# A change to a kernel

A Trainium2 kernel in Tile. Each change is traced through the code before it is run; then its result is given, and at the end why.

## The inputs

From the reference program:

~~~python
D_MODEL = 1024
BATCH = 1
SEQ = 1024
DEPTH = 1
HEAD_DIM = 64
N_MIXERS = 4
GROUP_W = D_MODEL // N_MIXERS
GROUP_HEADS = GROUP_W // HEAD_DIM
CONV_K = 31
GLA_DK = HEAD_DIM // 2
GLA_RANK = 16
GLA_TAU = 16.0
GLA_CHUNK = 64
DIL_PAIRS = ((128, 1), (512, 4), (2048, 16))
DIL_BLOCK = 128
ROPE_THETA = 10000.0
SGU_CHUNK = 128
D_FF = 2816
FFN_CONV_K = 3
EPS = 1e-6
NEG_INF = -1e30
IN_WIDTHS = (
    GROUP_W, GROUP_W,
    GROUP_HEADS * GLA_DK, GROUP_HEADS * GLA_DK,
    GROUP_W, GROUP_W, GLA_RANK,
    GROUP_W, GROUP_W, GROUP_W,
    GROUP_W, GROUP_W,
)
N_IN = sum(IN_WIDTHS)
kernel_name = 'hybrid_four_mixer_block'
_first_inputs = setup_inputs
_narrow_inputs = setup_inputs
~~~

The reference program's inputs, by name, type and shape:

~~~text
x: float32 [1, 1024, 1024]
c: float32 [1, 1024]
ada_w: float32 [1, 1024, 6144]
ada_b: float32 [1, 6144]
ln1_g: float32 [1, 1024]
w_in: float32 [1, 1024, 2576]
conv_w: float32 [1, 31, 256]
conv_b: float32 [1, 256]
cln_g: float32 [1, 256]
cln_b: float32 [1, 256]
gla_w2: float32 [1, 16, 128]
gla_b: float32 [1, 128]
gla_norm_g: float32 [1, 64]
sgu_ln_g: float32 [1, 256]
sgu_ln_b: float32 [1, 256]
sgu_w: float32 [1, 4, 128, 128]
sgu_b: float32 [1, 4, 128]
w_out: float32 [1, 1024, 1024]
ln2_g: float32 [1, 1024]
ffn_up: float32 [1, 1024, 5632]
ffn_conv_w: float32 [1, 3, 5632]
ffn_conv_b: float32 [1, 5632]
ffn_down: float32 [1, 2816, 1024]
lnf_g: float32 [1024]
~~~

## The kernel

This version passes the check below. Parts that the changes do not touch are left out, as marked.

~~~python
from contextlib import ExitStack, contextmanager, nullcontext
import concourse.bass as bass
from concourse import mybir
from concourse._compat import with_exitstack
from concourse.masks import make_identity
F32 = mybir.dt.float32
F32R = mybir.dt.float32r
I32 = mybir.dt.int32
AF = mybir.ActivationFunctionType
ALU = mybir.AluOpType
AX = mybir.AxisListType
P = 128
D = 1024
S = 1024
KT = D // P
NT = S // P
DFF = 2816
FT = DFF // P
CONV_K = 31
EPS = 1e-6
N_M = 15
N_K2 = 5
ADA_1 = ((0,), (1,), (2, 3), (4, 5), (6, 7))
C_AV, C_AG = 0, 256
C_BQ, C_BK, C_BV, C_BG = 512, 640, 768, 1024
C_CQ, C_CK, C_CV = 1296, 1552, 1808
C_DU, C_DV = 2064, 2320
FEAT_COLS = (C_AG + P, C_CQ, C_CK, C_CQ + P, C_CK + P, C_BQ, C_BK)
TOK_COLS = (C_DV, C_DU, C_CV, C_BV)
O_C, O_L1, O_L2, O_CG, O_CB, O_VB, O_GB, O_SB, O_AB = 0, 8, 16, 24, 26, 28, 30, 31, 35
O_CW = 83
O_FW = O_CW + 62
O_FB = O_FW + 132
N_COL = O_FB + 44
@with_exitstack
def trunk(ctx, tc, x, cols, ada_1, ada_2, ada_b, w_a, w_feat, w_tok, w_glr, gla_w2, gla_norm_g,
          sgu_ln_g, sgu_ln_b, sgu_wt, w_out, ffn_up, ffn_down, lnf_g,
          rope_cos, rope_sin, dil_mask, gla_mask, head_mask, out):
    nc = tc.nc
    ve, ac, gp, pe, sy = nc.vector, nc.scalar, nc.gpsimd, nc.tensor, nc.sync
    cst = ctx.enter_context(tc.tile_pool(name="cst", bufs=1))
    big = ctx.enter_context(tc.tile_pool(name="big", bufs=1))
    def t_h(dt=F32R):
        return big.tile([P, 512], dt, tag="h", name="h_t", bufs=32)
    def t_x(dt=F32):
        return big.tile([P, 1024], dt, tag="x1", name="x1_t", bufs=8)
    def t_wf():
        return big.tile([P, 1088], F32, tag="wf", name="wf_t", bufs=2)
    def t_wh():
        return big.tile([P, 1088], F32R, tag="wh", name="wh_t", bufs=4)
    def split(dst_h, dst_l, src, eng):
        ac.copy(dst_h, src)
        eng.tensor_tensor(dst_l, src, dst_h.bitcast(F32), op=ALU.subtract)
    def rsqrt(dst, ss, shape, scale, pool):
        v = pool.tile(shape, F32, tag="rs_v", name="rs_v", bufs=2)
        t = pool.tile(shape, F32, tag="rs_t", name="rs_t", bufs=2)
        ve.tensor_scalar(v, ss, scale, EPS, op0=ALU.mult, op1=ALU.add)
        ve.tensor_scalar(dst.bitcast(I32), v.bitcast(I32), -0.5, 1597463007.0, op0=ALU.mult, op1=ALU.add)
        for _ in range(3):
            ve.tensor_tensor(t, dst, dst, op=ALU.mult)
            ve.scalar_tensor_tensor(t, t, -0.5, v, op0=ALU.mult, op1=ALU.mult)
            ve.scalar_tensor_tensor(dst, t, 1.5, dst, op0=ALU.add, op1=ALU.mult)
    def load_split(src, n, eng=None):
        f = t_wf()
        sy.dma_start(f[:, :n], src)
        h, l = t_wh(), t_wh()
        split(h[:, :n], l[:, :n], f[:, :n], eng or gp)
        return h, l
    def mm3(ps, lh, ll, rh, rl, first, last):
        pe.matmul(ps, ll, rh, start=first, stop=False)
        pe.matmul(ps, lh, rl, start=False, stop=False)
        return pe.matmul(ps, lh, rh, start=False, stop=last)
    def half(g):
        return slice(g * 512, (g + 1) * 512)
    ms = cst.tile([P, NT], F32, name="ms")
    rr = cst.tile([P, NT], F32, name="rr")
    adab1 = cst.tile([P, 2, KT], F32, name="adab1")
    ident = cst.tile([P, P], F32, name="ident")
    make_identity(nc, ident)
    ones = cst.tile([P, P], F32, name="ones")
    gp.memset(ones, 1.0)
    col = cst.tile([P, 384], F32, name="col")
    sy.dma_start(col[:, :N_COL], cols)
    def cc(o, n=1):
        return col[:, o:o + n]
    cond = cst.tile([P, KT], F32, name="cond")
    dec = cst.tile([P, 16], F32, name="dec")
    mod = cst.tile([P, 5, KT], F32, name="mod")
    active = []
    def spawn(g):
        active.append(g)
    def step():
        for g in list(active):
            if next(g, 0) == 0:
                active.remove(g)
    def weave(main, *bgs):
        credit = [0.0] * len(bgs)
        for _ in main:
            for n, (g, rate) in enumerate(bgs):
                credit[n] += rate
                while credit[n] >= 1:
                    credit[n] -= 1
                    next(g, 0)
            step()
    def flush(*gens):
        for g in gens:
            for _ in g:
                step()
        while active:
            step()
    class Weights:
        def __init__(self, srcs):
            self.srcs, self.nd, self.f, self.ready, self.debt = srcs, 0, [], [], 0
        def dma(self):
            if self.nd < len(self.srcs):
                src, n = self.srcs[self.nd]
                f = t_wf()
                sy.dma_start(f[:, :n], src)
                self.f.append((f, n))
                self.nd += 1
        def split(self):
            if not self.f:
                self.dma()
            if self.f:
                f, n = self.f.pop(0)
                h, l = t_wh(), t_wh()
                split(h[:, :n], l[:, :n], f[:, :n], gp)
                self.ready.append((h, l))
                self.dma()
        def get(self):
            if not self.ready:
                self.split()
                self.debt += 1
            return self.ready.pop(0)
        def refill(self):
            yield 1
            if self.debt:
                self.debt -= 1
            else:
                self.split()
    ph1 = ExitStack()
    c1 = ph1.enter_context(tc.tile_pool(name="c1", bufs=1))
    sm1 = ph1.enter_context(tc.tile_pool(name="sm1", bufs=2))
    m1 = ph1.enter_context(tc.tile_pool(name="m1", bufs=1))
    ps1 = ph1.enter_context(tc.tile_pool(name="ps1", bufs=1, space=bass.MemoryType.PSUM))
    def t_m(dt=F32):
        return m1.tile([P, 1024], dt, tag="m", name="m_t", bufs=N_M)
    def p_s():
        return ps1.tile([P, 512], F32, tag="s", name="s_ps", bufs=8)
    def x_load(i):
        sy.dma_start(xt[i], x[i * P:(i + 1) * P, :])
    g1b = c1.tile([P, 1024], F32, name="g1b")
    xt = [t_x() for _ in range(NT)]
    ada_t = {}
    SQ = ((1, 2), (1, 3))
    PM = (4, 0, 0, 0, 0)
    def ada_load(p):
        ada_t[p] = []
        ts = ADA_1[p]
        for q in range(2 * len(ts)):
            f = (t_x() if ts[0] > 3 and q % 2 else t_m())
            sy.dma_start(f, ada_1[2 * ts[0] + q])
            ada_t[p].append(f.rearrange("p (k n) -> p k n", k=4 // len(ts)))
    def ada_block(p, k):
        nk = 4 // len(ADA_1[p])
        return ada_t[p][k // nk][:, k % nk, :]
    def ada_mac(p):
        acc = accs[p] = sm1.tile([P, 512], F32, tag="k2", name="acc1", bufs=N_K2)[:, :256 * len(ADA_1[p])]
        for k in range(PM[p], KT):
            if k == PM[p]:
                r = ve.tensor_scalar(acc, ada_block(p, k), cond[:, k:k + 1], None, op0=ALU.mult)
            else:
                r = ve.scalar_tensor_tensor(acc, ada_block(p, k), cond[:, k:k + 1], acc, op0=ALU.mult, op1=ALU.add)
        mac_last[:] = [r.ins]
    W1 = Weights([(w_a[k], 1024) for k in range(4)] + [(w_feat[FEAT_COLS.index(C_AG + P)], 1024)]
                 + [(w_feat[1], 1024), (w_feat[2], 1024), (w_tok[2, 0], 1024), (w_tok[2, 1], 1024), (w_feat[3], 1024), (w_feat[4], 1024)]
                 + [(w_glr[0], 1088), (w_glr[1], 1088), (w_tok[3, 0], 1024), (w_tok[3, 1], 1024), (w_feat[5], 1024), (w_feat[6], 1024)]
                 + [(w_tok[0, 0], 1024), (w_tok[0, 1], 1024), (w_tok[1, 0], 1024), (w_tok[1, 1], 1024)])
    for i in range(4):
        x_load(i)
    ada_load(0)
    W1.dma()
    ada_load(1)
    for i in range(4, 8):
        x_load(i)
    ada_load(2)
    ac.activation(cond, cc(O_C, 8), AF.Silu)
    ve.tensor_scalar(adab1[:, 0, :], cc(O_AB + 8, 8), 1.0, None, op0=ALU.add)
    ve.tensor_scalar(adab1[:, 1, :], cc(O_AB + 32, 8), 1.0, None, op0=ALU.add)
    def row_scale(tiles, g, outs, pool, on_ac=()):
        rsqrt(rr[:, 4 * g:4 * g + 4], ms[:, 4 * g:4 * g + 4], [P, 4], 1.0 / D, pool)
        for i in range(4):
            r = rr[:, 4 * g + i:4 * g + i + 1]
            if i in on_ac:
                ac.mul(outs[i], tiles[4 * g + i], r)
            else:
                scaled = ve.tensor_scalar(outs[i], tiles[4 * g + i], r, None, op0=ALU.mult)
        return scaled.ins
    @contextmanager
    def after(*ins):
        with ExitStack() as st:
            for i in ins:
                st.enter_context(tc.issue_after(i))
            yield
    def norm_T(rows, k, ps_tile):
        tp = ps_tile()
        for j in range(4):
            pe.transpose(tp[:, j * P:(j + 1) * P], rows[j][:, k * P:(k + 1) * P], ident)
        return tp
    xrT = [t_m() for _ in range(KT)]
    def norm1(g, behind=None):
        xr = xt[4 * g:4 * g + 4]
        for i in range(4):
            m = ms[:, 4 * g + i:4 * g + i + 1]
            if (g, i) in SQ:
                parts = sm1.tile([P, 2], F32, tag="sq2", name="sq2")
                junk = sm1.tile([P, 512], F32, tag="k2", name="junk", bufs=N_K2)
# ... lines 218 to 221 left out
            else:
                with tc.issue_after(behind) if behind else nullcontext():
                    ac.activation(g1b, xr[i], AF.Square, accum_out=m)
        return row_scale(xt, g, xr, sm1, (1, 3))
    def norm1_T(g, ks):
        for k in ks:
            tp = norm_T(xt[4 * g:4 * g + 4], k, p_s)
            (ve.tensor_copy if k in (3, 7) else ac.copy)(xrT[k][:, half(g)], tp)
    hH = [[None, None] for _ in range(KT)]
# ... lines 231 to 233 left out
    def ada_sum(p):
        for n in range(2 * len(ADA_1[p])):
            c = 2 * ADA_1[p][0] + n
            cs = slice(n * P, (n + 1) * P)
            ms_ = [(ada_block(p, k)[:, cs], cond[:, k:k + 1]) for k in range(PM[p])]
            if p in accs:
                ms_.append((accs[p][:, cs], ones[:, 0:1]))
            for i, (w, v) in enumerate(ms_):
                r = pe.matmul(sum_ps[:, c:c + 1], w, v, start=i == 0, stop=i == len(ms_) - 1)
        return r.ins
    def ada_mod(p):
        t0, n = ADA_1[p][0], len(ADA_1[p])
        tp, ks = sum_ps[:, 2 * t0:2 * (t0 + n)], slice(t0, t0 + n)
        ve.tensor_tensor(mod[:, 1, ks], tp[:, 0:n], cc(O_AB + t0, n), op=ALU.add)
        ve.tensor_tensor(mod[:, 0, ks], tp[:, n:2 * n], adab1[:, 0, ks], op=ALU.add)
        ve.tensor_tensor(mod[:, 0, ks], mod[:, 0, ks], cc(O_L1 + t0, n), op=ALU.mult)
    def modulate(ks, g):
        for k in ks:
            hf = xrT[k][:, half(g)]
            hH[k][g], hL[k][g] = t_h(), t_h()
            r = ac.activation(hH[k][g], hf, AF.Identity, bias=mod[:, 1, k:k + 1], scale=mod[:, 0, k:k + 1])
            if g:
                ve.tensor_scalar(hf, hf, mod[:, 0, k:k + 1], mod[:, 1, k:k + 1], op0=ALU.mult, op1=ALU.add)
            else:
                r = ac.activation(hf, hf, AF.Identity, bias=mod[:, 1, k:k + 1], scale=mod[:, 0, k:k + 1])
            gp.tensor_tensor(hL[k][g], hf, hH[k][g].bitcast(F32), op=ALU.subtract)
        return r
    def first(wk, ks, g):
        for k in ks:
            for n in range(3):
                for ft in range(4 - g):
                    cs = slice((k % 2) * 512 + ft * P, (k % 2) * 512 + (ft + 1) * P)
                    r = pe.matmul(a_ps[ft][g], wk[n == 1][:, cs], hL[k][g] if n == 2 else hH[k][g],
                                  start=k == 0 and n == 0, stop=k == KT - 1 and n == 2)
        return r.ins
    sum_ps = p_s()
    ve.memset(sum_ps, 0.0)
    scaled = norm1(0)
    norm1_T(0, range(2))
    with after(scaled):
        ada_mac(0)
        W1.split()
        with after(*mac_last):
            ada_mac(1)
    ada_sum(0)
    wk = W1.get()
    ada_mod(0)
    r0 = modulate(ADA_1[0], 0).ins
    a_ps = [[p_s(), None] for _ in range(4)]
    with after(ada_sum(1)):
# ... lines 284 to 289 left out
    for p in range(1, len(ADA_1)):
# ... lines 291 to 304 left out
        rounded = modulate(ks, 1)
        with tc.issue_after(rounded.ins):
            W1.split()
        if p + 1 < len(ADA_1):
            with after(*mac_last) if p > 1 else after(scaled):
                ada_mac(p + 1)
            ada_sum(p + 1)
        first(wk, ks, 1)
    W1.split()
    def proj_feat(done, halves=(0, 1)):
        wh, wl = W1.get()
# ... lines 316 to 369 left out
    def chain(*gens):
        for g in gens:
            yield from g
# ... lines 373 to 378 left out
    def gate(t, g, val, gt):
        ac.activation(hA[t][:, half(g)], gt, AF.Sigmoid)
        yield 1
        ve.tensor_tensor(hA[t][:, half(g)], val, hA[t][:, half(g)], op=ALU.mult)
# ... lines 383 to 397 left out
    def conv_norm():
        for g in range(2):
            mv = sm1.tile([P, 4, 2], F32, tag="mvD", name="mvA", bufs=2)
            rs = sm1.tile([P, 4], F32, tag="rsD", name="rsA", bufs=2)
            tk = t_m()
            for i in range(0, 4, 2):
# ... lines 404 to 410 left out
                for n in range(2):
                    st = sm1.tile([P, 6], F32, tag="bn", name="bn", bufs=2)
# ... lines 413 to 416 left out
            for i in range(4):
                tv = tk[:, i * 256:(i + 1) * 256]
                ve.tensor_scalar(tv, tv, mv[:, i, 0:1], rs[:, i:i + 1], op0=ALU.subtract, op1=ALU.mult)
            yield 1
            for t in range(2):
# ... lines 422 to 424 left out
                yield 1
                ac.activation(yA[t][:, half(g)], tp, AF.Identity, bias=cc(O_CB + t), scale=cc(O_CG + t))
    def silus():
        for t in range(2):
            ac.activation(yA[t], yA[t], AF.Silu)
            oT[t] = yA[t]
            have.update(((t, 0), (t, 1)))
        for i in range(2):
            ac.activation(sg[i], sg[i], AF.Silu)
            v3 = sg[i].rearrange("p (a e) -> p a e", e=64)
            gp.tensor_tensor(v3, v3, ngb.unsqueeze(1).broadcast_to([P, 16, 64]), op=ALU.mult)
            yield 1
        have.add("sg")
# ... lines 438 to 446 left out
    gp.affine_select(out=wT, in_=wT, pattern=[[0, 4], [1, P]], compare_op=ALU.is_ge, fill=0.0, base=0, channel_multiplier=-1)
    vD, uD = [], []
    def d_v(b, ps):
# ... lines 450 to 458 left out
        mv = sm1.tile([P, 4, 2], F32, tag="mvD", name="mvD", bufs=2)
        rs = sm1.tile([P, 4], F32, tag="rsD", name="rsD", bufs=2)
        for i in range(4):
            st = sm1.tile([P, 6], F32, tag="bn", name="bn", bufs=2)
# ... lines 463 to 465 left out
        for i in range(4):
            vv = v[:, i * 256:(i + 1) * 256]
            ve.tensor_scalar(vv, vv, mv[:, i, 0:1], rs[:, i:i + 1], op0=ALU.subtract, op1=ALU.mult)
        yield 1
        v3 = v.rearrange("p (i n) -> p i n", i=4)
        gp.tensor_tensor(v3, v3, lgb[:, 0:1, :].broadcast_to([P, 4, 256]), op=ALU.mult)
        gp.tensor_tensor(v3, v3, lgb[:, 1:2, :].broadcast_to([P, 4, 256]), op=ALU.add)
    def d_u(b, ps):
# ... lines 474 to 495 left out
        for n in range(2):
# ... lines 497 to 499 left out
            yield 1
            oH[6 + n][q], oL[6 + n][q] = t_h(), t_h()
            split(oH[6 + n][q], oL[6 + n][q], tp, ve)
    cosT, sinT = t_m(), t_m()
    sy.dma_start(cosT, rope_cos)
# ... lines 505 to 507 left out
    def rope(key):
        st = {}
        def done(g, ps):
            if g == 0:
                st["x"], st["y"] = t_m(), t_x()
            X, Y = st["x"], st["y"]
# ... lines 514 to 524 left out
            if key[1] == "0":
                qk[key] = t_m(F32R), t_x(F32R)
                split(*qk[key], Y, gp)
            else:
                qk[key] = Y
        return done
    def c_v(b, ps):
        if b == 0:
            vC.extend([t_m(), t_m()])
        yield 1
        ac.copy(vC[b // 2][:, half(b % 2)], ps)
    conv = conv_taps()
    def gate1(g, ps):
        return gate(1, g, a_ps[1][g], ps)
# ... lines 539 to 545 left out
    def attend(hp, qb):
# ... lines 547 to 552 left out
        mx = sm1.tile([P, 2, 3], F32, tag="mx", name="mx", bufs=4)
        den = mx[:, :, 2]
        scs, ss = [None, None], [None, None]
        def score(hl):
            r = slice(64 * hl, 64 * hl + 64)
            scs[hl] = []
            for c0, c1_ in chunks:
                sc = p_s()
                if hp == 0:
                    mm3(sc[:, :c1_ - c0], q_[0][r, qs], q_[1][r, qs], k_[0][r, c0:c1_], k_[1][r, c0:c1_], True, True)
                else:
                    pe.matmul(sc[:, :c1_ - c0], q_[r, qs], k_[r, c0:c1_], start=True, stop=True)
                scs[hl].append(sc)
        def masked(hl):
            s = ss[hl] = t_m()
            for m, (c0, c1_) in enumerate(chunks):
                mo = 896 - qb * P
                ve.tensor_tensor_reduce(s[:, c0:c1_], scs[hl][m][:, :c1_ - c0], maskT[:, mo + c0:mo + c1_], 1.0, -3e38,
                                        ALU.add, ALU.max, mx[:, hl, m:m + 1])
            if len(chunks) == 2:
                ve.tensor_tensor(mx[:, hl, 0:1], mx[:, hl, 0:1], mx[:, hl, 1:2], op=ALU.max)
            ve.tensor_scalar(mx[:, hl, 0:1], mx[:, hl, 0:1], -0.125, None, op0=ALU.mult)
        def expo(hl):
            s = ss[hl]
            ac.activation(s[:, :n], s[:, :n], AF.Exp, bias=mx[:, hl, 0:1], scale=0.125, accum_out=den[:, hl:hl + 1])
        def normed(hl):
            ve.reciprocal(den[:, hl:hl + 1], den[:, hl:hl + 1])
            if hl == 0:
                gp.tensor_tensor(ss[hl][:, :n], ss[hl][:, :n], den[:, hl:hl + 1].broadcast_to([P, n]), op=ALU.mult)
            else:
                ac.mul(ss[hl][:, :n], ss[hl][:, :n], den[:, hl:hl + 1])
# ... lines 584 to 596 left out
        for b0 in range(0, qb + 1, 4):
            nb = min(4, qb + 1 - b0)
            pts = []
            for hl in range(2):
# ... lines 601 to 603 left out
                pt = sm1.tile([P, 512], F32, tag="k2", name="pt", bufs=N_K2)
# ... lines 605 to 620 left out
    def attention(order):
        for hp, qb in order:
            spawn(attend(hp, qb))
            yield 1
    ngb = c1.tile([P, 64], F32, name="ngb")
    sy.dma_start(ngb, gla_norm_g.rearrange("a b -> (a b)").partition_broadcast(P))
    w2 = c1.tile([16, P], F32, name="w2")
    sy.dma_start(w2, gla_w2)
    gm = c1.tile([P, P], F32, name="gm")
    sy.dma_start(gm, gla_mask)
    bd = c1.tile([P, 256], F32, name="bd")
# ... lines 632 to 649 left out
    def glr_done(i, ps):
        yield 1
        ac.copy(sg[i // 4][:, (i % 4) * 256:(i % 4 + 1) * 256], ps[:, 0:256])
        lrs = sm1.tile([P, 16], F32, tag="lrs", name="lrs", bufs=2)
        ve.tensor_copy(lrs, ps[:, 256:272])
        yield 1
        tp = p_s()
        pe.transpose(tp[0:16, 0:P], lrs, ident)
        yield 1
        ve.tensor_copy(gt["lr"][0:16, i * P:(i + 1) * P], tp[0:16, 0:P])
        if i == NT - 1:
            spawn(gates())
    def gates():
        gY, gE, rst = t_m(), t_m(), gt["lr"]
        for g in range(2):
# ... lines 665 to 667 left out
            ve.tensor_scalar(gY[:, half(g)], tp, cc(O_GB), None, op0=ALU.add)
            ac.activation(gE[:, half(g)], tp, AF.Abs, bias=cc(O_GB))
        gp.memset(rst, 1.0)
        gp.memset(rst[:, 0:1024:64], 0.0)
        ac.activation(gE, gE, AF.Exp, scale=-1.0)
        ac.activation(gE, gE, AF.Ln, bias=1.0)
        yield 1
        ve.scalar_tensor_tensor(gY, gY, 0.0, gE, op0=ALU.min, op1=ALU.subtract)
        bc = gE
        ve.tensor_tensor_scan(bc, rst, gY, 0.0, ALU.mult, ALU.add)
        b3 = bc.rearrange("p (c t) -> p c t", t=64)
        ee = rst
        ve.tensor_tensor(ee.rearrange("p (c t) -> p c t", t=64), b3[:, :, 63:64].broadcast_to([P, 16, 64]), b3, op=ALU.subtract)
        yield 1
        eq, ek = gY, t_m()
        ac.activation(eq, bc, AF.Exp, scale=1.0 / 16)
        ac.activation(ee, ee, AF.Exp, scale=1.0 / 16)
        ac.activation(ek, bc, AF.Exp, scale=-1.0 / 16)
        ac.activation(dec, bc[:, 63:1024:64], AF.Exp, scale=1.0 / 16)
        gt.update(eq=eq, ek=ek, ee=ee)
    def b_q(g, ps):
        yield 1
        e = gt["eq"][:, half(g)]
        ve.scalar_tensor_tensor(e, ps, 32 ** -0.5, e, op0=ALU.mult, op1=ALU.mult)
    def b_k(g, ps):
        yield 1
        for n in ("ek", "ee"):
            e = gt[n][:, half(g)]
            ve.tensor_tensor(e, ps, e, op=ALU.mult)
    def b_v(b, ps):
        if b == 0:
            vB.extend([t_x(), t_x()])
        yield 1
        ac.copy(vB[b // 2][:, half(b % 2)], ps)
    ada_flat = ada_b.rearrange("a b -> (a b)")
    def ada_rest(sec, bc=None):
        for blk in range(4):
            c0 = sec * 1024 + blk * 256
            acc = sm1.tile([P, 256], F32, tag="k1", name="acc2", bufs=4)
            for q in range(4):
                f = sm1.tile([P, 2, 256], F32, tag="k2", name="ad2", bufs=N_K2)
# ... lines 709 to 716 left out
            if bc is not None:
                adb = sm1.tile([P, 256], F32, tag="k1", name="adb", bufs=4)
# ... lines 719 to 725 left out
            else:
# ... lines 727 to 729 left out
                for j in range(2):
                    k = blk * 2 + j
                    if sec != 4:
                        ve.tensor_tensor(mod[:, sec if sec == 3 else 4, k:k + 1], tp[:, j:j + 1], cc(O_AB + sec * 8 + k), op=ALU.add)
                    else:
                        ve.scalar_tensor_tensor(mod[:, 2, k:k + 1], tp[:, j:j + 1], adab1[:, 1, k:k + 1],
                                                cc(O_L2 + k), op0=ALU.add, op1=ALU.mult)
    def modulations():
        yield from ada_rest(2, g1b)
        have.add("g1")
        yield from chain(ada_rest(3), ada_rest(4), ada_rest(5))
# ... lines 741 to 745 left out
    def split_o(kt, g):
        oH[kt][g], oL[kt][g] = t_h(), t_h()
        src = oT[kt][0][:, half(oT[kt][1])] if kt in (2, 3) else oT[kt][:, half(g)]
        split(oH[kt][g], oL[kt][g], src, gp if kt % 2 else ve)
    attz, kvz = [], []
    kez = c1.tile([P, 2, 2, P], F32, name="kez")
    gmb = gm.bitcast(I32).unsqueeze(1).broadcast_to([P, 4, P])
    bdm = bd.bitcast(I32).unsqueeze(1).broadcast_to([P, 2, 256])
    def gla_tiles():
        attz.extend([t_m(), t_m()])
        kvz.append(t_m().rearrange("p (a n) -> p a n", a=2))
        for z in (attz[0], attz[1], kvz[0], kez):
            gp.memset(z, 0.0)
    state = [None]
    def gla_att(q):
        for h in range(4):
            hs = slice(32 * h, 32 * h + 32)
            pa_ = p_s()
            for j in range(4):
                ts = slice((4 * q + j) * P, (4 * q + j + 1) * P)
                pe.matmul(pa_[:, j * P:(j + 1) * P], gt["ek"][hs, ts], gt["eq"][hs, ts], start=True, stop=True)
            at = attz[h // 2][:, half(h % 2)]
            ve.copy_predicated(at.rearrange("p (j n) -> p j n", j=4), gmb, pa_.rearrange("p (j n) -> p j n", j=4))
            if h % 2:
                yield 1
    def gla_tile(q, j, ob):
        T = 4 * q + j
        tp = p_s()
# ... lines 774 to 785 left out
        for c in range(2):
            sts.append(state[0])
            st = sm1.tile([P, 256], F32, tag="k1", name="st", bufs=4)
# ... lines 789 to 807 left out
    def gla(q):
# ... lines 809 to 817 left out
        gp.tensor_tensor(ob, ob, sg[q], op=ALU.mult)
        ss = sm1.tile([P, 16], F32, tag="ssB", name="ssB", bufs=2)
        ve.tensor_reduce(ss, sq.rearrange("p (a e) -> p a e", e=64), axis=AX.X, op=ALU.add)
        rB = sm1.tile([P, 16], F32, tag="rB", name="rB", bufs=2)
        rsqrt(rB, ss, [P, 16], 1.0 / 64, sm1)
        o3 = ob.rearrange("p (a e) -> p a e", e=64)
        ve.tensor_tensor(o3, o3, rB.unsqueeze(2).broadcast_to([P, 16, 64]), op=ALU.mult)
# ... lines 825 to 828 left out
        for n in range(2):
# ... lines 830 to 837 left out
            else:
                oH[2 + n][q], oL[2 + n][q] = t_h(), t_h()
                split(oH[2 + n][q], oL[2 + n][q], tp, ve)
    def splits(pairs):
        for kt, g in pairs:
            while (kt, g) not in have:
                yield 1
            split_o(kt, g)
            yield 1
    def delay(n, g):
        for _ in range(n):
            yield 1
        yield from g
    def linear():
        gla_tiles()
        yield from chain(gla(0), gla(1))
# ... lines 854 to 859 left out
    while "g1" not in have:
        next(ada)
        step()
    x1 = [None] * NT
    KORD = ((0, 1), (4, 5), (6, 7), (2, 3))
    WO = [(q, a) for _ in range(2) for q in range(2) for a in range(4)]
    def out_weights(q, a):
        wo.append(load_split(w_out[q, a], 1024))
    wo = []
    def out_more():
        yield 1
        if WO:
            out_weights(*WO.pop(0))
    def out_proj(g):
        x_again(g)
        for q in range(2):
            pos = [p_s() for _ in range(4)]
            for a in range(4):
                wh, wl = wo.pop(0)
                for i in range(4):
                    ts = slice(i * P, (i + 1) * P)
                    for n, kt in enumerate(KORD[a]):
                        mm3(pos[i], oH[kt][g][:, ts], oL[kt][g][:, ts], wh[:, half(n)], wl[:, half(n)],
                            a == 0 and n == 0, a == 3 and n == 1)
# ... lines 884 to 888 left out
    def out_done(ii, cs, po):
        yield 1
        t = sm1.tile([P, 512], F32, tag="k2", name="mix", bufs=N_K2)
        ve.tensor_tensor(t, po, g1b[:, cs], op=ALU.mult)
        gp.tensor_tensor(x1[ii][:, cs], x1[ii][:, cs], t, op=ALU.add)
    def x_again(g):
        for i in range(4 * g, 4 * g + 4):
            x1[i] = t_x()
            sy.dma_start(x1[i], x[i * P:(i + 1) * P, :])
    h2H = [[None, None] for _ in range(KT)]
    h2L = [[None, None] for _ in range(KT)]
    dr = ctx.enter_context(tc.tile_pool(name="dr", bufs=1, space=bass.MemoryType.DRAM))
    x1d = [dr.tile([P, 1024], F32, name=f"x1d{i}") for i in range(NT)]
    hd = [dr.tile([P, 512], F32, name=f"hd{k}") for k in range(KT)]
    def norm2_col(g, k, xr, hf, ps):
        tp = norm_T(xr, k, ps)
        ve.tensor_scalar(hf, tp, mod[:, 2, k:k + 1], mod[:, 3, k:k + 1], op0=ALU.mult, op1=ALU.add)
    def norm2(g):
        xr = [t_m() for _ in range(4)]
        for i in range(4):
            ac.activation(xr[i], x1[4 * g + i], AF.Square, accum_out=ms[:, 4 * g + i:4 * g + i + 1])
        row_scale(x1, g, xr, sm1)
        for i in range(4 * g, 4 * g + 4):
            sy.dma_start(x1d[i], x1[i])
        yield 1
        for k in range(KT):
            hf = sm1.tile([P, 512], F32, tag="k2", name="hf", bufs=N_K2)
            norm2_col(g, k, xr, hf, p_s)
            h2H[k][g], h2L[k][g] = t_h(), t_h()
            split(h2H[k][g], h2L[k][g], hf, gp if k % 2 else ve)
            sy.dma_start(hd[k], hf)
            yield 1
    out_weights(*WO.pop(0))
    out_weights(*WO.pop(0))
    for _ in range(4):
        next(lin, 0)
        step()
    sp = splits([(kt, 0) for kt in (2, 3)] + [(kt, 1) for kt in (4, 5, 0, 1)])
    for _ in range(2):
        next(sp, 0)
        next(lin, 0)
        step()
    weave(out_proj(0), (lin, 0.59), (sp, 0.7), (ada, 2.2))
    flush(lin, sp, ada)
    n0 = norm2(0)
    weave(out_proj(1), (n0, 0.75))
    flush(n0)
    ph1.close()
    ph2 = ctx.enter_context(tc.tile_pool(name="ph2", bufs=1, reuse_waits="tile"))
    ps2 = ctx.enter_context(tc.tile_pool(name="ps2", bufs=1, space=bass.MemoryType.PSUM, reuse_waits="tile"))
    def p_c(tag="c", bufs=1):
        return ps2.tile([P, 512], F32, tag=tag, name=tag + "_ps", bufs=bufs)
    def p_a():
        return p_c("a", 2)
    def p_e():
        return p_c("e")
    def p_y():
        return ps2.tile([P, 1024], F32, tag="y", name="y_ps", bufs=2)
    def t_4(dt=F32, name="m4_t"):
        return ph2.tile([P, 1024], dt, tag="m4", name=name, bufs=7)
    def t_t(dt=F32R):
        return ph2.tile([P, 512], dt, tag="ht", name="ht_t", bufs=24)
    def lo(t):
        return t[:, 0:512]
    def hi(t):
        return t[:, 512:1024]
    def up_conv(f, z, y):
        ac.activation(y, z, AF.Identity, bias=cc(O_FB + f), scale=cc(O_FW + 88 + f))
        for n in (1, 2):
            ve.scalar_tensor_tensor(y[:, n:], z[:, :S - n], cc(O_FW + 88 - 44 * n + f), y[:, n:], op0=ALU.mult, op1=ALU.add)
    NJ = FT // 2
    pd = [{} for _ in range(NJ)]
    wt = [{} for _ in range(NJ)]
    even = []
    def gated(f, ya, yb):
        pt = t_x()
        ac.activation(pt, ya, AF.Silu)
        ve.tensor_tensor(ya, pt, yb, op=ALU.mult)
        yield 1
        ac.copy(pt, ya)
        j, d = f // 2, pd[f // 2]
        if f % 2 == 0:
            d["11"] = dr.tile([P, 512], F32, name=f"p11_{j}")
            s_ = t_4()
            ve.tensor_tensor(lo(s_), lo(ya), hi(pt), op=ALU.subtract)
            even.append((pt, s_))
            yield 1
            sy.dma_start(d["11"], lo(pt))
            return
        pe_, s3 = even.pop(0)
        po, ps_ = dr.tile([P, 1024], F32, name=f"po_{j}"), [dr.tile([P, 1024], F32, name=f"ps{n}_{j}") for n in range(2)]
        d.update({"12": lo(po), "22": hi(po), "S1": lo(ps_[0]), "S2": hi(ps_[0]), "S3": lo(ps_[1]), "S4": hi(ps_[1])})
        s1 = t_4()
        ve.tensor_tensor(lo(s1), hi(pe_), hi(ya), op=ALU.add)
        ve.tensor_tensor(hi(s1), hi(ya), lo(s3), op=ALU.subtract)
        ve.tensor_tensor(hi(s3), lo(ya), hi(s1), op=ALU.subtract)
        yield 1
        sy.dma_start(po, pt)
        yield 1
        sy.dma_start(ps_[0], s1)
        yield 1
        sy.dma_start(ps_[1], s3)
    def weight_sums(j):
        we, wo_ = t_x(), t_x()
        for t, f in ((we, 2 * j), (wo_, 2 * j + 1)):
            sy.dma_start(t, ffn_down[f * P:(f + 1) * P, :])
        yield 1
        yield 1
        ve.tensor_tensor(lo(we), hi(we), lo(we), op=ALU.subtract)
        yield 1
        ve.tensor_tensor(hi(we), hi(wo_), hi(we), op=ALU.subtract)
        yield 1
        ve.tensor_tensor(hi(wo_), hi(wo_), lo(we), op=ALU.subtract)
        yield 1
        ve.tensor_tensor(lo(wo_), lo(wo_), hi(wo_), op=ALU.subtract)
        yield 1
        de, do = dr.tile([P, 1024], F32, name=f"we_{j}"), dr.tile([P, 1024], F32, name=f"wo_{j}")
        sy.dma_start(de, we)
        sy.dma_start(do, wo_)
        wt[j] = {"T1": lo(de), "T3": hi(de), "T4": lo(do), "T2": hi(do)}
    T = {n: [None] * 4 for n in ("11", "21", "22", "T1", "T2", "T3", "T4")}
    for k in range(4):
        T["11"][k] = (h2H[k][0], h2L[k][0])
        T["21"][k] = (h2H[k + 4][0], h2L[k + 4][0])
    ops, pairs, za = {}, {}, {}
    EARLY = 7
    def early_weights(f):
        a = t_4() if f in (2, 3) else t_wf()
        sy.dma_start(a[:, :1024], ffn_up[f])
        for p, s in (("P1", lo(a)), ("P2", hi(a))):
            if f in (2, 3):
                ops[f, p] = t_t(), t_t()
            else:
                t = t_wh()
                ops[f, p] = lo(t), hi(t)
            split(*ops[f, p], s, ve if f < 4 else gp)
    def raw_weights(f):
        if f < FT:
            r = pairs[f] = dict(a=t_4(), b=t_4())
            sy.dma_start(r["a"], ffn_up[f])
            sy.dma_start(r["b"], ffn_up[FT + f])
    def left(f, p):
        r = pairs[f]
        a, b = r["a"], r["b"]
        if "s12" not in r:
            r["s12"] = t_wf()
            s1, s2 = lo(r["s12"]), hi(r["s12"])
            gp.tensor_tensor(s1, lo(b), hi(b), op=ALU.add)
            gp.tensor_tensor(s2, s1, lo(a), op=ALU.subtract)
        if p == "P7":
            r["s34"] = t_wf()
            gp.tensor_tensor(lo(r["s34"]), lo(a), lo(b), op=ALU.subtract)
        if p == "P3":
            gp.tensor_tensor(hi(r["s34"]), hi(a), hi(r["s12"]), op=ALU.subtract)
        src = dict(P1=lambda: lo(a), P2=lambda: hi(a), P6=lambda: hi(r["s12"]), P5=lambda: lo(r["s12"]),
                   P7=lambda: lo(r["s34"]), P3=lambda: hi(r["s34"]), P4=lambda: hi(b))[p]()
        t = t_wh()
        ops[f, p] = lo(t), hi(t)
        split(*ops[f, p], src, gp)
    SEQ = ("P1", "P2", "P6", "P5", "P7", "P3", "P4")
    RIGHT = dict(P1="11", P2="21", P6="T2", P5="T1", P7="T3", P3="22", P4="T4")
    def chain_mm(ps, lh, ll, rh, rl, start, stop):
        pe.matmul(ps, ll, rh, start=start, stop=False, skip_group_check=True)
        pe.matmul(ps, lh, rl, start=False, stop=False, skip_group_check=True)
        return pe.matmul(ps, lh, rh, start=False, stop=stop, skip_group_check=True)
    def product(ps, f, p, start):
        th, tl = ops.pop((f, p))
        for k in range(4):
            rh, rl = T[RIGHT[p]][k]
            ks = slice(k * P, (k + 1) * P)
            chain_mm(ps, th[:, ks], tl[:, ks], rh, rl, start and k == 0, k == 3)
    banks = {}
    def early_1(*fs):
        for f in fs:
            za[f], banks[f] = t_x(), p_a()
            product(banks[f], f, "P1", True)
            ac.copy(hi(za[f]), banks[f])
    def early_2(*fs):
        for f in fs:
            product(banks[f], f, "P2", False)
            ac.copy(lo(za[f]), banks[f])
    raw = {}
    tps = [p_c, p_e, lambda: lo(p_y()), lambda: lo(p_y())]
    hfs = {}
    def token_rows(n):
        tp = [norm_T(x1[4:], k, tps[2 * (n % 2) + m]) for m, k in enumerate((n, n + 4))]
        b12, b22 = hfs[n] = [t_t(F32) if n < 3 else ph2.tile([P, 512], F32, tag="k2", name="hf2", bufs=2) for _ in range(2)]
        sc, sh = (mod[:, r, n + 4:n + 5] for r in (2, 3))
        ac.activation(b12, tp[0], AF.Identity, bias=dsh[:, n:n + 1], scale=mod[:, 2, n:n + 1])
        ac.activation(b22, tp[1], AF.Identity, bias=sh, scale=sc)
        ve.scalar_tensor_tensor(b12, tp[1], sc, b12, op0=ALU.mult, op1=ALU.subtract)
    def token_split(name, n, src, tile, eng):
        T[name][n] = tile(), tile()
        split(*T[name][n], src, eng)
    def block_T2(n):
        b11 = lo(raw[n])
        ve.tensor_tensor(b11, b11, hfs[n][0], op=ALU.add)
        token_split("T2", n, b11, t_t, ve)
    def block_T1(n):
        token_split("22", n, hfs[n][1], t_h, gp)
        ve.tensor_tensor(hfs[n][1], hfs[n][1], lo(raw[n]), op=ALU.subtract)
        token_split("T1", n, hfs[n][1], t_t, ve if n % 2 else gp)
    def block_T3(n):
        token_split("T3", n, hfs[n][0], t_t, gp)
    def block_T4(n):
        b21 = hi(raw[n])
        ve.tensor_tensor(b21, b21, lo(raw[n]), op=ALU.subtract)
        token_split("T4", n, b21, t_h, ve if n % 2 else gp)
    dsh = ph2.tile([P, 32], F32, name="dsh")[:, 0:4]
    ve.tensor_tensor(dsh, mod[:, 3, 0:4], mod[:, 3, 4:8], op=ALU.subtract)
    for f in range(2):
        early_weights(f)
    for i in range(4, NT):
        junk = p_y()
        ac.activation(junk, x1[i], AF.Square, accum_out=ms[:, i:i + 1])
        sy.dma_start(x1d[i], x1[i])
    row_scale(x1, 1, x1[4:], ph2)
    early_weights(2)
    for n in range(4):
        raw[n] = t_4()
        sy.dma_start(lo(raw[n]), hd[n])
        sy.dma_start(hi(raw[n]), hd[n + 4])
    early_1(0, 1)
    early_2(0, 1)
    early_weights(3)
    early_weights(4)
    token_rows(0)
    early_1(2, 3)
    token_rows(1)
    block_T2(0)
    early_2(2, 3)
    early_weights(5)
    token_rows(2)
    block_T2(1)
    early_1(4)
    token_rows(3)
    block_T2(2)
    block_T2(3)
    early_2(4)
    early_weights(6)
    early_1(5, 6)
    for n in range(4):
        block_T1(n)
    for n in range(4):
        block_T3(n)
    for n in range(4):
        block_T4(n)
    early_2(5, 6)
    def gate_rows():
        g = t_4()
        for n in range(2):
            dg = t_x()
            tp = p_e()
            for j in range(4):
                gp.tensor_scalar(dg[:, j * P:(j + 1) * P], ident, mod[:, 4, 4 * n + j:4 * n + j + 1], None, op0=ALU.mult)
            for j in range(4):
                js = slice(j * P, (j + 1) * P)
                pe.matmul(tp[:, js], ones, dg[:, js], start=True, stop=True)
            ac.copy(g[:, half(n)], tp)
        return g
    SEQ2 = SEQ
    LEFT2 = dict(P1="11", P2="12", P6="S2", P5="S1", P7="S3", P3="S4", P4="22")
    RIGHT2 = dict(P6="T2", P5="T1", P7="T3", P4="T4")
    PLAIN2 = dict(P1=(0, 0), P2=(1, 0), P3=(1, 1))
    PART = dict(P1=(0, 0), P2=(0, 0), P6=(0, 1), P5=(1, 1), P7=(1, 1), P3=(0, 1), P4=(1, 0))
    todo2 = [(p, j) for p in SEQ2 for j in range(NJ)]
    raw2, ops2 = {}, {}
    def load2(n):
        if n >= len(todo2):
            return
        p, j = todo2[n]
        r = raw2[n] = t_wf() if n % 4 == 3 and n > 11 else t_4()
        sy.dma_start(lo(r), pd[j][LEFT2[p]])
        if p in RIGHT2:
            src = wt[j][RIGHT2[p]]
        else:
            odd, c = PLAIN2[p]
            src = ffn_down[(2 * j + odd) * P:(2 * j + odd + 1) * P, c * 512:(c + 1) * 512]
        sy.dma_start(hi(r), src)
    def split2(n):
        if n >= len(todo2):
            return
        r = raw2.pop(n)
        ops2[n] = t_t(), t_t(), t_h(), t_h()
        split(*ops2[n][:2], lo(r), ve)
        split(*ops2[n][2:], hi(r), gp)
    LEAD, LOADS2, LEAD2 = 3, 10, 8
    todo = [(f, p) for f in range(FT) for p in SEQ[2 if f < EARLY else 0:]]
    raw_weights(0)
    for n in range(LEAD):
        left(*todo[n])
    last_f, sums = None, iter(range(NJ))
    for n, (f, p) in enumerate(todo):
        if f != last_f:
            last_f = f
            raw_weights(f + 1)
            if f not in za:
                za[f] = t_x()
            zb, ba = t_x(), p_a()
        if n + LEAD < len(todo):
            left(*todo[n + LEAD])
        if p == "P5" and f >= EARLY and (f - EARLY) * NJ // 13 != (f - EARLY + 1) * NJ // 13 and f < EARLY + 13:
            spawn(weight_sums(next(sums)))
        if p in ("P1", "P6", "P7", "P4"):
            if p == "P6" and f < EARLY:
                ac.copy(ba, hi(za[f]))
            product(ba, f, p, p == "P1")
            ac.copy(dict(P1=lo(za[f]), P6=hi(za[f]), P7=hi(zb), P4=lo(zb))[p], ba)
            if p == "P7":
                ve.tensor_tensor(hi(zb), bc_, hi(zb), op=ALU.add)
        elif p == "P5":
            bc_ = p_c()
            product(bc_, f, p, True)
            ve.tensor_tensor(hi(za[f]), bc_, hi(za[f]), op=ALU.add)
        else:
            be = p_e()
            product(be, f, p, True)
            dst = lo(za[f]) if p == "P2" else hi(za[f])
            ve.tensor_tensor(dst, be, dst, op=ALU.add)
        if p == "P3":
            ya = p_y()
            up_conv(f, za[f], ya)
        if p == "P4":
            yb = p_y()
            up_conv(FT + f, zb, yb)
            spawn(gated(f, ya, yb))
        if f == FT - 2 and p == "P4":
            g2b = gate_rows()
        left_ = len(todo) - n - 1
        if left_ < LOADS2:
            load2(LOADS2 - 1 - left_)
        if left_ < LEAD2:
            split2(LEAD2 - 1 - left_)
        step()
    ssq = ph2.tile([P, NT, 4], F32, name="ssq")
    lnf = []
    def norm_scale():
        t = t_4()
        lnf.append(t)
        sy.dma_start(t, lnf_g.rearrange("a b -> (a b)").partition_broadcast(P))
        yield 1
        yield 1
        yield 1
        ve.tensor_scalar(t, t, -1.0 / 8192, None, op0=ALU.mult)
    def final_rows():
        for i in range(4):
            ac.activation(p_y(), x1[i], AF.Square, accum_out=ms[:, i:i + 1])
        yield 1
        rsqrt(rr[:, 0:4], ms[:, 0:4], [P, 4], 1.0 / D, ph2)
        ve.tensor_scalar(rr[:, 0:4], rr[:, 0:4], -8192.0, None, op0=ALU.mult)
        yield 1
        for i in range(4):
            r = rr[:, i:i + 1]
            if i % 2:
                ac.mul(x1[i], x1[i], r)
                gp.tensor_tensor(x1[i], x1[i], lnf[0], op=ALU.mult)
            else:
                ve.scalar_tensor_tensor(x1[i], x1[i], r, lnf[0], op0=ALU.mult, op1=ALU.mult)
            yield 1
            if i:
                sy.dma_start(out[(i - 1) * P:i * P, :], x1[i - 1])
        yield 1
        sy.dma_start(out[3 * P:4 * P, :], x1[3])
    def final(i, nh, again):
        ss = ssq[:, i, :]
        cs = half(nh)
        junk = t_h(F32)
        ac.activation(junk, x1[i][:, cs], AF.Square, accum_out=ss[:, 0:1])
        (ve if again else gp).tensor_tensor(x1[i][:, cs], x1[i][:, cs], lnf[0][:, cs], op=ALU.mult)
        yield 1
        ve.tensor_scalar(ss[:, nh + 1:nh + 2], ss[:, 0:1], 1.0 / D, ss[:, 2 - nh:3 - nh] if again else EPS, op0=ALU.mult, op1=ALU.add)
        if again:
            v, w, u = ss[:, nh + 1:nh + 2], rr[:, i:i + 1], ss[:, 3:4]
            ve.tensor_scalar(w.bitcast(I32), v.bitcast(I32), -0.5, 1597463007.0, op0=ALU.mult, op1=ALU.add)
            for c in (1.0, -2.0, 16.0):
                ve.scalar_tensor_tensor(u, w, v, w, op0=ALU.mult, op1=ALU.mult)
                ve.scalar_tensor_tensor(w, u, 3.0 * c * c, w, op0=ALU.subtract, op1=ALU.mult)
            ac.mul(x1[i][:, half(1 - nh)], x1[i][:, half(1 - nh)], w)
            ve.tensor_scalar(x1[i][:, cs], x1[i][:, cs], w, None, op0=ALU.mult)
            sy.dma_start(out[i * P:(i + 1) * P, :], x1[i])
    def evict(p, i, ps):
        th, c = PART[p]
        ii, cs = 4 * th + i, half(c)
        t = t_h(F32)
        ve.tensor_tensor(t, ps, g2b[:, cs], op=ALU.mult)
        yield 1
        (ve if p == "P4" else gp).tensor_tensor(x1[ii][:, cs], x1[ii][:, cs], t, op=ALU.add)
        yield 1
        if p == "P7":
            yield from final(ii, 1, False)
        if p == "P3" and i == 3:
            yield from final_rows()
        if p == "P4":
            yield from final(ii, 0, True)
    def evict_now(p, i, ps):
        g = evict(p, i, ps)
        next(g)
        active.append(g)
    def mm_block(n, i, ps, start):
        lh, ll, rh, rl = ops2[n]
        js = slice(i * P, (i + 1) * P)
        chain_mm(ps, lh[:, js], ll[:, js], rh, rl, start, todo2[n][1] == NJ - 1)
    TAIL = 7
    for n, (p, j) in enumerate(todo2):
        load2(n + LOADS2)
        split2(n + LEAD2)
        if p == "P1":
            if 1 <= j <= NT:
                x1[j - 1] = t_x()
                sy.dma_start(x1[j - 1], x1d[j - 1])
            if j == 0:
                xa = [p_a(), p_c(), p_a(), p_e()]
        if p == "P2" and j == 2:
            spawn(norm_scale())
        if p in ("P2", "P5") and j == 0:
            ys = [p_y(), p_y()]
            xb = [lo(ys[0]), hi(ys[0]), lo(ys[1]), hi(ys[1])]
        bank = xb if p in ("P2", "P5", "P3") else xa
        start = p in ("P1", "P2", "P5") and j == 0
# ... lines 1308 to 1363 left out
def kernel(**inputs):
# ... lines 1365 to 1369 left out
    for name, a in host_arrays(inputs).items():
        arrays[f"in_{name}"] = a
        args.append(nc.dram_tensor(f"in_{name}", a.shape, mybir.dt.from_np(a.dtype), kind="ExternalInput").ap())
    out = nc.dram_tensor("out", (S, D), F32, kind="ExternalOutput").ap()
# ... lines 1374 to 1378 left out
~~~

## The check

Each version is built for the chip and then run in the instruction-level simulator with its race detector on. The run must end, and the outputs must be finite and agree with the reference within bounds. A version can fail by a data race, a semaphore race, a deadlock, NaN or inf, wrong values, a read of memory that it has not written, or a refusal by the build. The simulator fills memory that was never written with NaN and refuses most reads of bytes that still belong to an earlier tile. Tile gives a tile its slot at its first write; tiles of one tag take their slots in the order in which the code first writes them, while other ready work may be reordered; a deadlock over slots is found when the kernel is built.

## Change 1, to the kernel above

~~~diff
--- before.py
+++ after.py
@@ -50,7 +50,7 @@
         return big.tile([P, 1088], F32R, tag="wh", name="wh_t", bufs=4)
     def split(dst_h, dst_l, src, eng):
         ac.copy(dst_h, src)
-        eng.tensor_tensor(dst_l, src, dst_h.bitcast(F32), op=ALU.subtract)
+        return eng.tensor_tensor(dst_l, src, dst_h.bitcast(F32), op=ALU.subtract)
     def rsqrt(dst, ss, shape, scale, pool):
         v = pool.tile(shape, F32, tag="rs_v", name="rs_v", bufs=2)
         t = pool.tile(shape, F32, tag="rs_t", name="rs_t", bufs=2)
@@ -1067,42 +1067,42 @@
         for f in fs:
             product(banks[f], f, "P2", False)
             ac.copy(lo(za[f]), banks[f])
-    raw = {}
-    tps = [p_c, p_e, lambda: lo(p_y()), lambda: lo(p_y())]
-    hfs = {}
+    raw, tok = {}, {}
     def token_rows(n):
-        tp = [norm_T(x1[4:], k, tps[2 * (n % 2) + m]) for m, k in enumerate((n, n + 4))]
-        b12, b22 = hfs[n] = [t_t(F32) if n < 3 else ph2.tile([P, 512], F32, tag="k2", name="hf2", bufs=2) for _ in range(2)]
-        sc, sh = (mod[:, r, n + 4:n + 5] for r in (2, 3))
-        ac.activation(b12, tp[0], AF.Identity, bias=dsh[:, n:n + 1], scale=mod[:, 2, n:n + 1])
-        ac.activation(b22, tp[1], AF.Identity, bias=sh, scale=sc)
-        ve.scalar_tensor_tensor(b12, tp[1], sc, b12, op0=ALU.mult, op1=ALU.subtract)
+        if n == 0:
+            tok[n] = p_c(), p_e()
+        else:
+            y = p_y()
+            tok[n] = lo(y), hi(y)
+        b12, b22 = tok[n]
+        for k, t in ((n, b12), (n + 4, b22)):
+            norm_T(x1[4:], k, lambda: t)
+            ac.activation(t, t, AF.Identity, bias=mod[:, 3, k:k + 1], scale=mod[:, 2, k:k + 1])
+        ve.tensor_tensor(b12, b22, b12, op=ALU.subtract)
     def token_split(name, n, src, tile, eng):
         T[name][n] = tile(), tile()
-        split(*T[name][n], src, eng)
+        return split(*T[name][n], src, eng).ins
     def block_T2(n):
-        b11 = lo(raw[n])
-        ve.tensor_tensor(b11, b11, hfs[n][0], op=ALU.add)
-        token_split("T2", n, b11, t_t, ve)
+        b12, b22 = tok[n]
+        token_split("T3", n, b12, t_t, ve)
+        ve.tensor_tensor(b12, lo(raw[n]), b12, op=ALU.add)
+        return token_split("T2", n, b12, t_t, ve)
     def block_T1(n):
-        token_split("22", n, hfs[n][1], t_h, gp)
-        ve.tensor_tensor(hfs[n][1], hfs[n][1], lo(raw[n]), op=ALU.subtract)
-        token_split("T1", n, hfs[n][1], t_t, ve if n % 2 else gp)
-    def block_T3(n):
-        token_split("T3", n, hfs[n][0], t_t, gp)
+        b12, b22 = tok[n]
+        b21 = hi(raw[n])
+        token_split("22", n, b22, t_h, ve)
+        ve.tensor_tensor(b22, b22, b12, op=ALU.subtract)
+        ve.tensor_tensor(b21, b21, b12, op=ALU.subtract)
+        token_split("T1", n, b22, t_t, ve)
     def block_T4(n):
-        b21 = hi(raw[n])
-        ve.tensor_tensor(b21, b21, lo(raw[n]), op=ALU.subtract)
-        token_split("T4", n, b21, t_h, ve if n % 2 else gp)
-    dsh = ph2.tile([P, 32], F32, name="dsh")[:, 0:4]
-    ve.tensor_tensor(dsh, mod[:, 3, 0:4], mod[:, 3, 4:8], op=ALU.subtract)
+        token_split("T4", n, hi(raw[n]), t_h, gp)
     for f in range(2):
         early_weights(f)
     for i in range(4, NT):
         junk = p_y()
         ac.activation(junk, x1[i], AF.Square, accum_out=ms[:, i:i + 1])
         sy.dma_start(x1d[i], x1[i])
-    row_scale(x1, 1, x1[4:], ph2)
+    row_scale(x1, 1, x1[4:], ph2, on_ac=(1, 3))
     early_weights(2)
     for n in range(4):
         raw[n] = t_4()
@@ -1129,8 +1129,6 @@
     early_1(5, 6)
     for n in range(4):
         block_T1(n)
-    for n in range(4):
-        block_T3(n)
     for n in range(4):
         block_T4(n)
     early_2(5, 6)
~~~

### Trace

1. The diff in order.
 - `split` now returns its `tensor_tensor`.
 - `token_rows` drops the SBUF tiles `hfs`. It holds its results in PSUM as `tok[n]`: n=0 in tags `c` and `e`, n=1..3 in one `p_y()` each.
 - The activations run in place on PSUM, and `dsh` is removed.
 - `token_split` returns `.ins`.
 - `block_T2` first makes T3 and then T2, both in `t_t` (tag `ht`).
 - `block_T1` reads `tok[n]`, makes "22" in `t_h` and T1 in `t_t`, and also forms b21.
 - `block_T4` only splits.
 - `row_scale` gets `on_ac=(1, 3)`.
 - The `block_T3` loop is removed.
 - The call sequence between `raw[n] = t_4()` and `early_1(5, 6)` is untouched.

2. The return values. `split(...)` returns the instruction object, and `.ins` is taken from it in `token_split`, in the style of `scaled.ins` and `r.ins`. The other callers ignore the return. The results of `block_T2` are used nowhere in the printed lines, so no ordering comes from them.

3. `row_scale(..., on_ac=(1, 3))`. For i=1 and 3 it runs `ac.mul(outs[i], tiles[4 * g + i], r)`. For i=0 and 2 `scaled` is set, so `scaled.ins` exists. The operands are SBUF tiles in place with a [P,1] scale, and `norm1` makes the same call. This closes.

4. Arithmetic of the new rows. For k=n, `t = tp*mod2 + mod3`; the same for k=n+4. Then b12 = b22 - b12. The old form was `tp1*sc - (tp0*mod2 + mod3[n] - mod3[n+4])`, which equals b22 - b11. T2 = b11 + b12 uses `lo(raw[n])`, as before. T1 was b22 - b11 and the old code used `lo(raw[n])` after that buffer had become b11+b12, so T1 = b22 - T2. The new code subtracts b12, and b12 has been overwritten with `lo(raw[n]) + b12` in `block_T2`, which is the same value. T4 was b21 - lo(raw) after update, and the new b21 - b12 equals it. T3 is taken before b12 is overwritten. The names agree on values.

5. Operand legality. `split` with PSUM sources now uses `ve`, and `block_T4` with `gp` reads `hi(raw[n])` in SBUF, so GpSimd never touches PSUM. But `ve.tensor_tensor(b12, b22, b12, op=ALU.subtract)` has both inputs in PSUM: `tok[0]` is in banks c and e, and the others are halves of a y tile. The Trainium skill's PSUM page says a VectorE instruction may take at most one tensor input from PSUM, with the second read as zeros and no error reported. On the chip b12 would become b22. `ve.tensor_tensor(b22, b22, b12, ...)` in `block_T1` does it again. This is a real fault. No printed line shows whether the builder checks it or the simulator models it.

6. PSUM slots. The `ps2` tags are c (1 bank), a (2), e (1) and y (2 slots of 2 banks): 1+2+1+4 = 8 banks, so y cannot have more than its two slots. The y first writes are four junk tiles, then Y1 (`tok[1]`), Y2 (`tok[2]`) and Y3 (`tok[3]`). Y1 and Y2 fill both slots once the junks are released. Y3 then needs Y1's slot. Who reads Y1 last?

7. Readers of Y1. `block_T2(1)` comes before `token_rows(3)`. The later readers are in `for n in range(4): block_T1(n)`. For n=1 that is the split of "22" from b22, the subtraction `b22 - b12`, the subtraction into b21, and the split of T1 from b22. All of these are written after `token_rows(3)`. In the old code p_y tiles were fully read inside `token_rows`, so the same call order had no such hold.

8. Could the scheduler simply run `block_T1(1)` ahead of the transposes of `token_rows(3)`? Other ready work may move, so tag order decides. Count `ht` by hand. `early_weights(2)` writes 4 tiles and `early_weights(3)` writes 4. Then each `block_T2(n)` writes T3[n] (2) and T2[n] (2), so n=0..3 adds 16 and reaches 24. The T1 tiles follow: T1[0] is tiles 25-26 and T1[1] is tiles 27-28. Tiles of one tag are first written in code order, so the first write of T1[1] must follow those of T3[3] and T2[3].

9. T3[3] is `ac.copy(dst_h, src)` with src = `tok[3][0]`, the lower half of Y3. The chain is therefore as follows.
 - Y3's first transpose waits for Y1's release.
 - Y1's release waits for `token_split("T1", 1, b22, t_t, ve)`.
 - That split's first write to its `ht` tile waits its turn behind T3[3].
 - T3[3] waits for Y3 to be written.
 
 The cycle is closed. The 24 `ht` slots do not help: slots for tiles 25-28 come free after `early_1(2, 3)`, but the turn does not.

10. Does the tag `h` path open it? `token_split("22", 1, b22, t_h, ve)` can go ahead if `h` slots are free, but it is only one of Y1's readers, and the T1 split remains. `reuse_waits="tile"` on the pool cannot release a tile that still has a pending reader.

11. `tok[0]` in c and e: `early_1` and `early_2` use only `p_a`, and the next `p_c`, `p_e` come in the main loop after the blocks. No further hold arises there. With `hfs` gone, tag `k2` in `ph2` is not used by this section, so SBUF shrinks.

12. PSUM accesses within a bank: `norm_T` writes, then ScalarE rewrites in place, then VectorE. These are data dependencies on the same tile, and Tile orders them. The half `b22` lies in its own bank. No race is seen.

13. Weighing. Two faults stand. The two-PSUM-input operands would give wrong numbers on the chip, or a refusal if the builder checks them, but no printed line says so. The slot cycle Y3 -> Y1 -> T1[1] -> T3[3] -> Y3 holds on every schedule that respects tag order, and it is met while the kernel is built, before any value is computed. The forecast is a deadlock over slots, with a builder refusal of the double PSUM input as the main alternative.

Verdict before the run: it deadlocks (chance of passing: 3 in 100).

### Result

The version was refused by the build.

~~~text
AssertionError: tensor_tensor: in0 and in1 cannot both be in PSUM; an instruction reads at most one non-scalar input from PSUM (copy one to SBUF first)
  line 1373, in kernel: trunk(tc, *args, out)
  line 1115, in trunk: token_rows(0)
  line 1081, in token_rows: ve.tensor_tensor(b12, b22, b12, op=ALU.subtract)
~~~

## Trying a fix

Step 5 found this: line 1081, reached from `token_rows(0)` at line 1115, is the subtraction whose in0 `b22` and in1 `b12` lie in PSUM. The `block_T1` subtraction and the slot cycle of steps 6 to 9 need mending too; one operand must be SBUF.

~~~diff
--- before.py
+++ after.py
@@ -1076,8 +1076,9 @@
             tok[n] = lo(y), hi(y)
         b12, b22 = tok[n]
-        for k, t in ((n, b12), (n + 4, b22)):
+        top = ph2.tile([P, 512], F32, tag="k2", name="hf2", bufs=2)
+        for k, t, dst in ((n, b12, top), (n + 4, b22, b22)):
             norm_T(x1[4:], k, lambda: t)
-            ac.activation(t, t, AF.Identity, bias=mod[:, 3, k:k + 1], scale=mod[:, 2, k:k + 1])
-        ve.tensor_tensor(b12, b22, b12, op=ALU.subtract)
+            ac.activation(dst, t, AF.Identity, bias=mod[:, 3, k:k + 1], scale=mod[:, 2, k:k + 1])
+        ve.tensor_tensor(b12, b22, top, op=ALU.subtract)
     def token_split(name, n, src, tile, eng):
         T[name][n] = tile(), tile()
@@ -1086,12 +1087,13 @@
         b12, b22 = tok[n]
         token_split("T3", n, b12, t_t, ve)
-        ve.tensor_tensor(b12, lo(raw[n]), b12, op=ALU.add)
-        return token_split("T2", n, b12, t_t, ve)
+        b11 = lo(raw[n])
+        ve.tensor_tensor(b11, b11, b12, op=ALU.add)
+        return token_split("T2", n, b11, t_t, ve)
     def block_T1(n):
-        b12, b22 = tok[n]
-        b21 = hi(raw[n])
+        b22 = tok[n][1]
+        t2, b21 = lo(raw[n]), hi(raw[n])
         token_split("22", n, b22, t_h, ve)
-        ve.tensor_tensor(b22, b22, b12, op=ALU.subtract)
-        ve.tensor_tensor(b21, b21, b12, op=ALU.subtract)
+        ve.tensor_tensor(b22, b22, t2, op=ALU.subtract)
+        ve.tensor_tensor(b21, b21, t2, op=ALU.subtract)
         token_split("T1", n, b22, t_t, ve)
     def block_T4(n):
@@ -1121,4 +1123,6 @@
     token_rows(2)
     block_T2(1)
+    block_T1(0)
+    block_T1(1)
     early_1(4)
     token_rows(3)
@@ -1128,5 +1132,5 @@
     early_weights(6)
     early_1(5, 6)
-    for n in range(4):
+    for n in range(2, 4):
         block_T1(n)
     for n in range(4):
~~~

Every subtraction now has at most one PSUM input. `block_T1(1)` precedes `token_rows(3)`, so `Y1` is released without `T3[3]`; its `ht` tiles end at number 20 of 24 slots. Tiles 25 to 32 reuse the eight of `early_weights(2)` and `early_weights(3)`, and `t_h` adds 16. The two `k2` buffers return to space the change had freed. Left-out users of PSUM or `ph2` remain a risk, but a pass is expected. Chance of passing: 85 in 100.

The patched version passed the check.

The run confirms that the patched lines build and pass the check; the patched version was not run on a chip. The patch cures the operand fault in `token_rows` and in `block_T1`. The moved `block_T1` calls answer the predicted slot cycle, but no run tested them alone, so they are not proven necessary; the cycle of step 9 needs only `block_T1(1)` moved. One row and the T2 sum now lie in SBUF instead of PSUM.

## Why change 1 failed

The deciding rule is that one VectorE instruction reads at most one non-scalar input from PSUM. It is stated in the message and in the PSUM page of the Trainium skill. Before the change, `b12` and `b22` were SBUF tiles written by activations out of PSUM, so the `scalar_tensor_tensor` in `token_rows` had only `tp[1]` in PSUM, and the `block_T1` subtraction had no PSUM input.

On a chip. The build refuses this version, so no program exists and nothing reaches a chip.

The trace in hindsight. Step 5 found the exact line and rule, and the message settles what it had to leave open: the builder checks this operand pair.

Step 4 has one false name. It says that the old form of `b12` equals b22 - b11. It equals the row of `n + 4` less the row of `n`, both from `x1[4:]`, that is b22 less the old b12, while b11 is `lo(raw[n])`. Its conclusion that the values agree holds, because the new subtraction forms that same difference.

Step 13 went wrong in ranking the slot cycle first as "met while the kernel is built, before any value is computed". The operands of this `tensor_tensor` are checked as its call is traced, while slots are scheduled on leaving the tile context. `token_rows(0)` therefore fails before any slot is considered.

The counts recheck: tag `ht` gets 8 tiles from `early_weights` and 16 from `block_T2`, making 24, and `tok[1]` and `tok[2]` fill both `y` slots. The cycle of step 9 looks sound by that count, but no run reached it. The patched version lacks it, because `block_T1(1)` now stands before `token_rows(3)`, so its turn in `ht` no longer comes behind `T3[3]`. Its pass does not show that the old call order would have deadlocked.

To carry over. When a change keeps intermediates in PSUM, list the memory of every tensor input of each VectorE instruction on them, `scalar_tensor_tensor` included; a [P, 1] pointer scalar does not count. Rank an illegal operand that the builder checks as the call is traced ahead of a slot deadlock, which is found only at scheduling.
